# A change to a kernel

A Trainium2 kernel in raw Bass for eight cores. Each change is traced through the code before it is run; then its result is given, and at the end why.

## The inputs

From the reference program:

~~~python
D_MODEL = 1024
BATCH = 2
SEQ = 8192
DEPTH = 1
MEM_LEN = 256
CONV_CH = 512
CONV_WIDTH = 31
N_HEADS = 8
N_KV_HEADS = 2
HEAD_DIM = 64
GQ = N_HEADS // N_KV_HEADS
ATTN_W = N_HEADS * HEAD_DIM
KV_W = N_KV_HEADS * HEAD_DIM
WINDOW = 128
BLOCK = 128
D_MIX = CONV_CH + ATTN_W
D_IN = 2 * CONV_CH + ATTN_W + 2 * KV_W
MEM_HEADS = 4
MEM_HEAD_DIM = D_MODEL // MEM_HEADS
N_GROUPS = 4
EXPERTS_PER_GROUP = 4
N_EXPERTS = N_GROUPS * EXPERTS_PER_GROUP
TOP_K = 2
D_EXPERT = D_MODEL // 2
ALPHA = (2.0 * DEPTH) ** 0.25
BETA = (8.0 * DEPTH) ** -0.25
LN_EPS = 1e-5
kernel_name = 'hybrid_conformer_swa_sink_memory_hmoe'
def setup_inputs(seed: int = 0) -> dict:
    key = jax.random.key(seed)
    ks = jax.random.split(key, 26)
    L = DEPTH
    def nrm(k, shape, scale):
        return jax.random.normal(k, shape, jnp.float32) * scale
    return {
        'x': nrm(ks[0], (BATCH, SEQ, D_MODEL), 1.0),
        'mem': nrm(ks[1], (BATCH, MEM_LEN, D_MODEL), 1.0),
        'w_in': nrm(ks[2], (L, D_MODEL, D_IN), D_MODEL ** -0.5),
        'b_in': nrm(ks[3], (L, D_IN), 0.01),
        'w_dw': nrm(ks[4], (L, CONV_WIDTH, CONV_CH), CONV_WIDTH ** -0.5),
        'b_dw': nrm(ks[5], (L, CONV_CH), 0.01),
        'g_conv_norm': 1.0 + nrm(ks[6], (L, CONV_CH), 0.02),
        'b_conv_norm': nrm(ks[7], (L, CONV_CH), 0.01),
        'attn_sinks': nrm(ks[8], (L, N_HEADS), 0.5),
        'w_out': nrm(ks[9], (L, D_MIX, D_MODEL), BETA * D_MIX ** -0.5),
        'g_ln1': 1.0 + nrm(ks[10], (L, D_MODEL), 0.02),
        'b_ln1': nrm(ks[11], (L, D_MODEL), 0.01),
        'w_mq': nrm(ks[12], (L, D_MODEL, D_MODEL), D_MODEL ** -0.5),
        'w_mkv': nrm(ks[13], (L, D_MODEL, 2 * D_MODEL), D_MODEL ** -0.5),
        'w_mo': nrm(ks[14], (L, D_MODEL, D_MODEL), BETA * D_MODEL ** -0.5),
        'g_ln2': 1.0 + nrm(ks[15], (L, D_MODEL), 0.02),
        'b_ln2': nrm(ks[16], (L, D_MODEL), 0.01),
        'w_group': nrm(ks[17], (L, D_MODEL, N_GROUPS), D_MODEL ** -0.5),
        'b_group': nrm(ks[18], (L, N_GROUPS), 0.01),
        'w_router': nrm(ks[19], (L, N_GROUPS, D_MODEL, EXPERTS_PER_GROUP), D_MODEL ** -0.5),
        'b_router': nrm(ks[20], (L, N_GROUPS, EXPERTS_PER_GROUP), 0.01),
        'w_gate': nrm(ks[21], (L, N_EXPERTS, D_MODEL, D_EXPERT), D_MODEL ** -0.5),
        'w_up': nrm(ks[22], (L, N_EXPERTS, D_MODEL, D_EXPERT), D_MODEL ** -0.5),
        'w_down': nrm(ks[23], (L, N_EXPERTS, D_EXPERT, D_MODEL), BETA * D_EXPERT ** -0.5),
        'g_ln3': 1.0 + nrm(ks[24], (L, D_MODEL), 0.02),
        'b_ln3': nrm(ks[25], (L, D_MODEL), 0.01),
    }
~~~

## The kernel

This version passes the check below. Parts that the changes do not touch are left out, as marked.

~~~python
import numpy as np
from contextlib import ExitStack
import concourse.bass as bass
import concourse.mybir as mybir
from concourse.bass_utils import run_bass_kernel_spmd
F32, BF16 = mybir.dt.float32, mybir.dt.bfloat16
I32, U8, F16 = mybir.dt.int32, mybir.dt.uint8, mybir.dt.float16
ds = bass.ds
AF = mybir.ActivationFunctionType
ALU = mybir.AluOpType
AX = mybir.AxisListType
NCORES = 8
D = 1024
SEQ = 8192
TOK = 2048
NG = 4
GT = 512
HALO = 128
XW = HALO + TOK
# ... lines 20 to 23 left out
NRING = 4
NBLK = 47
EXPB = 24576
class T:
    __slots__ = ("ap", "w", "r", "dsem", "dcnt", "name", "wsame")
    def __init__(self, ap=None, name=""):
        self.ap = ap
        self.w = None
        self.r = {}
        self.dsem = None
        self.dcnt = 0
        self.name = name
# ... lines 36 to 42 left out
class Sched:
    def __init__(self, nc, stack):
# ... lines 45 to 52 left out
        pool = list(self.sem_pool)
# ... lines 54 to 61 left out
    def _collect(self, e, reads, writes):
        deps = {}
        def add(tok, raw):
            if tok is None:
                return
            sem, val = tok
            if sem is e.sem:
                if e.name == "pe":
                    return
            k = sem.name if hasattr(sem, "name") else id(sem)
            k = id(sem)
            if e.observed.get(k, 0) >= val:
                return
            if k not in deps or deps[k][1] < val:
                deps[k] = (sem, val)
        for t in reads:
            add(t.w, True)
        for t in writes:
            add(t.w, False)
            for tok in t.r.values():
                add(tok, False)
        waits = list(deps.values())
        for sem, val in waits:
            e.observed[id(sem)] = val
        return waits
    def op(self, eng, fn, reads=(), writes=(), inc=True, attach=True):
        e = self.engs[eng]
        waits = self._collect(e, reads, writes)
        if inc:
            e.count += 1
            tok = (e.sem, e.count)
        else:
            tok = (e.sem, e.count + 1)
        for t in reads:
            t.r[id(e.sem)] = tok
        for t in writes:
            t.w = tok
            t.r = {}
        esem = e.sem
        can_attach = attach and eng in ("act", "dve", "pool")
        def emit(h):
            ws = list(waits)
            last = ws.pop() if (ws and can_attach) else None
            for sem, val in ws:
                h.wait_ge(sem, val)
            ins = fn(h)
            if last is not None:
                ins._wait_ge(last[0], last[1])
            if inc:
                ins.then_inc(esem, 1)
        e.ops.append(emit)
    def dma(self, queue, out_ap, in_ap, reads=(), writes=(), sem_tile=None, track=True, **kw):
        self.dmaf(queue, lambda h: h.dma_start(out=out_ap, in_=in_ap, **kw), reads, writes, sem_tile, track)
    def dmaf(self, queue, fn, reads=(), writes=(), sem_tile=None, track=True):
        e = self.engs[queue]
        waits = self._collect(e, reads, writes)
        st = sem_tile
        if st.dsem is None:
            st.dsem = self.newsem("d")
        st.dcnt += 1
        tok = (st.dsem, 16 * st.dcnt)
        for t in reads:
            t.r[id(st.dsem)] = tok
        for t in writes:
            t.w = tok
            t.r = {}
        if track:
            self.pending_dma[id(st.dsem)] = tok
        dsem = st.dsem
        def emit(h):
            for sem, val in waits:
                h.wait_ge(sem, val)
            fn(h).then_inc(dsem, 16)
        e.ops.append(emit)
    def wait_all_dma(self, eng="sp"):
# ... lines 137 to 143 left out
    def flush(self):
        self.wait_all_dma("sp")
# ... lines 146 to 154 left out
def build_program():
# ... lines 156 to 158 left out
        return dt(name, list(shape), dtype, kind="ExternalInput").ap()
    xT = din("xT", [D, XW])
    xtok = din("xtok", [TOK, D])
    flag = din("flag", [128, 1])
    memT = din("memT", [D, 256])
    w_in = din("w_in", [D, 1792])
    b_in = din("b_in", [128, 14])
    bv_rep = din("bv_rep", [128, 128])
    wdw = din("wdw", [128, 4 * 31])
    cpar = din("cpar", [128, 12])
    sinks = din("sinks", [128, 4])
    w_out = din("w_out", [D, D])
# ... lines 171 to 175 left out
    b_rt = din("b_rt", [128, 20])
    wexp = din("wexp", [16, 128, 12288])
    masks = din("masks", [128, 3 * 512])
    consts = din("consts", [128, 7 * 128])
    identf = din("identf", [128, 128])
    rconst = din("rconst", [128, 640])
    wbf = dt("wbf", [16 * 128 * 12288], BF16, kind="Internal").ap()
# ... lines 183 to 186 left out
    with ExitStack() as stack:
        S = Sched(nc, stack)
        ec = stack.enter_context
        def sb(name, shape, dtype, st=None):
            return (st or stack).enter_context(nc.sbuf_tensor(name, list(shape), dtype))
        banks = []
# ... lines 193 to 196 left out
        def bank():
            b = banks[bstate["i"] % 8]
            bstate["i"] += 1
            return b
        def mm(out_ap, outT_, lhsT, rhs, reads, start, stop):
            S.op("pe", lambda h: h.matmul(out_ap, lhsT=lhsT, rhs=rhs, start=start, stop=stop),
                 reads=reads, writes=[outT_], inc=stop)
        par_b_in = sb("p_b_in", [128, 14], F32)
        par_cpar = sb("p_cpar", [128, 12], F32)
        par_sinks = sb("p_sinks", [128, 4], F32)
        par_flag = sb("p_flag", [128, 1], F32)
        par_bv = sb("p_bv", [128, 128], F32)
        par_wdw = sb("p_wdw", [128, 4 * 31], F32)
        par_brt = sb("p_brt", [128, 20], F32)
        cst = sb("cst", [128, 7 * 128], BF16)
        idf = sb("idf", [128, 128], F32)
        par_t = T(name="params")
        ident_b = cst[:, 0:128]
        ones0 = cst[:, 128:256]
        ones1 = cst[:, 256:384]
        ones512 = cst[:, 384:512]
# ... lines 218 to 231 stand in the diff
             reads=[par_t], writes=[sinkexp_t])
        lg = sb("lg", [128, 16, 20], F32)
# ... lines 234 to 249 stand in the diff
        def layernorm(z_ap, z_t, nch, ones_ap, outs, tmp, ntok=GT, post=None):
            for c in range(nch):
# ... lines 252 to 300 left out
        def ln_tmps(st, pfx, nch):
# ... lines 302 to 307 left out
            tt_ = sb(pfx + "tt", [128, 2, GT], F32, st)
            return (zb, [T() for _ in range(nch)], z2b, [T() for _ in range(nch)], rstd, T(), nmr, nmr_t,
# ... lines 310 to 331 stand in the diff
            qb = sb("qb", [128, 4, GT], BF16, st)
            qb_t = T()
            kA = sb("kA", [128, 128 + GT], BF16, st)
            kB = sb("kB", [128, 128 + GT], BF16, st)
            kh_t, kb_t = T(), T()
            vz = sb("vz", [128, 5, 2, 128], BF16, st)
            vh_t, vb_t = T(), T()
            sg = sb("sg", [128, 2, GT], F32, st)
            sg_t = [T(), T()]
            yc = sb("yc", [128, 4, GT], F32, st)
            yc_t = [T() for _ in range(4)]
            lt = ln_tmps(st, "c", 4)
            pT = sb("pT", [128, 2, 4, GT], BF16, st)
            pT_t = [[T() for _ in range(4)] for _ in range(2)]
            den = sb("den", [128, 2, 2, GT], F32, st)
# ... lines 347 to 354 stand in the diff
            def mem_kv(n):
                w = wkv[n % 2]
                if n < 2:
                    for c in range(4):
                        pb, pb_t = bank()
# ... lines 360 to 365 left out
                else:
                    for mc in range(2):
                        pb, pb_t = bank()
# ... lines 369 to 371 left out
                        S.op("act", lambda h, pb=pb, mc=mc: h.activation(
                            out=vm[:, mc, (n - 2) * 512:(n - 1) * 512], in_=pb[:, :], func=AF.Copy),
                            reads=[pb_t], writes=[vm_t])
            S.op("pool", lambda h: h.memset(kA[:], 0.0), writes=[kh_t, kb_t])
# ... lines 376 to 483 stand in the diff
                              lambda c, gc=gc: ymix[:, c, gc], lambda c, g=g: ymT[c][g])], lt)
                def scores(b):
# ... lines 486 to 488 left out
                    for kv in range(2):
                        kX = kA if kv == 0 else kB
# ... lines 491 to 537 left out
                for b in range(4):
# ... lines 539 to 541 left out
                    pv(b)
                conv_ln()
# ... lines 544 to 559 stand in the diff
                      writes=[wmq_t[q4]], sem_tile=wmq_t[q4])
            for hf in range(2):
# ... lines 562 to 567 stand in the diff
                S.dma("sp", lng[:, i, :], lnrow[:, i * D:(i + 1) * D].to_broadcast([128, D]), writes=[],
                      sem_tile=lng_t)
# ... lines 570 to 580 stand in the diff
            x1T = sb("x1T", [128, 8, GT], BF16, st)
            x1T_t = T()
            qm = sb("qm", [128, 8, GT], BF16, st)
            qm_t = [T() for _ in range(8)]
# ... lines 585 to 587 left out
            rl_t = [T(), T()]
            x2T = sb("x2T", [128, 2, 8, 128], F32, st)
# ... lines 590 to 600 stand in the diff
                    for s_ in reversed(range(ns)):
                        i = step - s_
                        if 0 <= i < n:
                            stages[s_](i)
            def ln_stages(g, gi):
# ... lines 606 to 622 left out
                def s_d(q):
                    i = (4 * g + q) % NXT
                    S.op("dve", lambda h: h.tensor_tensor(out=xt[:, i, :], in0=xt[:, i, :], in1=lng[:, gi, :],
                                                          op=ALU.mult),
                         reads=[lng_t, xt_t[i]], writes=[xt_t[i]])
# ... lines 628 to 633 stand in the diff
                i = tt % NXT
                for hf in range(2):
# ... lines 636 to 642 stand in the diff
                m = lnst[:, lb + q, :]
                for hf in range(2):
                    S.op("dve", lambda h, hf=hf: h.bn_stats(out=m[:, 6 * hf:6 * hf + 6],
                                                            in_=xt[:, i, hf * 512:(hf + 1) * 512]),
                         reads=[xt_t[i]], writes=[lnst_t[lb + q]])
                S.op("dve", lambda h: h.bn_aggr(out=m[:, 12:14], in_=m[:, 0:12]), reads=[lnst_t[lb + q]],
                     writes=[lnst_t[lb + q]])
                S.op("dve", lambda h: h.tensor_scalar(m[:, 14:15], m[:, 13:14], EPS, None, op0=ALU.add),
                     reads=[lnst_t[lb + q]], writes=[lnst_t[lb + q]])
            def cast_x(g, q):
                i = (4 * g + q) % NXT
                S.op("act", lambda h: h.activation(out=xbf[:, q % 2, :], in_=xt[:, i, :], func=AF.Copy),
                     reads=[xt_t[i]], writes=[xbf_t[q % 2]])
# ... lines 656 to 662 stand in the diff
                    pv_ = pb[:, :].bitcast(BF16)
                    for k in range(8):
# ... lines 665 to 679 left out
            def s3(g):
# ... lines 681 to 708 left out
                for hd in range(4):
                    if hd + 1 < 4:
                        sc(hd + 1)
# ... lines 712 to 718 stand in the diff
                    cast_x(g, q)
                    S.dma("sp", x2b[tt * 128:(tt + 1) * 128, :], xbf[:, q % 2, :], reads=[xbf_t[q % 2]],
                          writes=[x2b_t[q % 2]], sem_tile=xbf_s[q % 2])
                    S.dma("sp", x2f[tt * 128:(tt + 1) * 128, :], xt[:, i, :], reads=[xt_t[i]],
                          writes=[x2f_t[q]], sem_tile=xt_s[q])
                return s_a, fin
            def router(g):
                for q in range(4):
# ... lines 727 to 744 left out
                    pb, pb_t = bank()
                    for k in range(8):
                        mm(pb[:, 0:20], pb_t, x2T[:, b2, k, :], wrt[:, k, :], [x2T_t[b2][k // 4], lng_t],
# ... lines 748 to 754 stand in the diff
                              sem_tile=xt_l[tl % NXT])
            def run1(g):
# ... lines 757 to 761 left out
                s_a, fin = s4(g)
                skew(4, [s_a] + ln_stages(g, 2) + [fin])
# ... lines 764 to 771 stand in the diff
                s3(g)
                if g > 0:
                    router(g - 1)
                run4(g)
# ... lines 776 to 781 stand in the diff
            RB = (nc.sbuf_base + 31) // 32 * 32
# ... lines 783 to 791 stand in the diff
                S.dma("sp", lng3[:, i, :], lnrow[:, (4 + i) * D:(5 + i) * D].to_broadcast([128, D]), writes=[],
                      sem_tile=lng3_t)
            lng3_t.w = (lng3_t.dsem, 16 * lng3_t.dcnt)
            i48 = rc[:, 0:48]
            cj = rc[:, 48:52]
            koff = rc[:, 52:76]
# ... lines 798 to 916 left out
            V = sb("V", [1, 1152], F32, st)
# ... lines 918 to 922 left out
            def vop(fn, writes=()):
                S.op("dve", fn, reads=[V_t, Q_t, rc_t], writes=[V_t] + list(writes))
# ... lines 925 to 934 left out
            vop(lambda h: h.tensor_scalar(VI[:, 0:48], VI[:, 0:48], NRING - 1, None, op0=ALU.bitwise_and))
            vop(lambda h: h.tensor_scalar(slf, VI[:, 0:48], float(EXPB), float(RB), op0=ALU.mult, op1=ALU.add))
# ... lines 937 to 942 stand in the diff
                                                 op0=ALU.add, op1=ALU.add), writes=[tab_t])
            vop(lambda h: h.tensor_copy(out=tabL[:, :, 1], in_=slf), writes=[tab_t])
# ... lines 945 to 948 left out
            loff = bass.RuntimeValue.of_register_unchecked(lregs[0], min_val=0, max_val=15 * 128 * EXPB,
# ... lines 950 to 960 stand in the diff
            def gather_x(b):
                S.dmaf("pool", lambda h: h.indirect_dma_start(
                    out=xg[:, b % 3, :], out_offset=None, in_=x2b[:, :],
                    in_offset=bass.IndirectOffsetOnAxis(ap=idx[:, b:b + 1], axis=0)),
                    reads=[idx_t] + x2b_t, writes=[xg_t[b % 3]], sem_tile=xg_t[b % 3])
            xgT = sb("xgT", [128, 2, 8, 128], BF16, st)
            xgT_t = [T(), T()]
            sgm = sb("sgm", [128, 2, 512], F32, st)
            sgm_t = [T(), T()]
            hx = sb("hx", [128, 2, 512], BF16, st)
# ... lines 971 to 977 left out
            def reg_w(b, lo, hi):
                S.op("pe", lambda h: h.reg_load(pregs[b % 2][lo:hi], tabW[0:1, b, lo:hi]), reads=[tab_t], inc=False)
            def wv(b, k):
                return z8[:, ds(prv[b % 2][k] - RB, 1024)].bitcast(BF16)
            def tx(b):
                pb, pb_t = banks[4]
                pv_ = pb[:, :].bitcast(BF16)
                i = b % 2
                for k in range(8):
                    S.op("pe", lambda h, k=k: h.transpose(out=pv_[:, k * 128:(k + 1) * 128],
                                                          in_=xg[:, b % 3, k * 128:(k + 1) * 128], identity=ident_b),
                         reads=[xg_t[b % 3], cst_t], writes=[pb_t], inc=(k == 7))
# ... lines 990 to 1008 stand in the diff
                pv_ = pb[:, :].bitcast(BF16)
                for k in range(4):
                    S.op("pe", lambda h, k=k: h.transpose(out=pv_[:, k * 128:(k + 1) * 128],
                                                          in_=hx[:, i, k * 128:(k + 1) * 128], identity=ident_b),
                         reads=[hx_t[i], cst_t], writes=[pb_t], inc=(k == 3))
                S.op("dve", lambda h: h.tensor_copy(out=hT[:, i, :], in_=pv_[:, 0:512]),
                     reads=[pb_t], writes=[hT_t[i]])
            def dn(b):
# ... lines 1017 to 1030 left out
                S.dma("sp", Yd[b * 128:(b + 1) * 128, :], yb[:, b % 3, :], reads=yb_t[b % 3], writes=[Y_t[b % 3]],
                      sem_tile=yb_s[b % 3])
# ... lines 1033 to 1035 left out
                gather_x(b)
            reg_w(0, 0, 16)
# ... lines 1038 to 1059 stand in the diff
            zf = sb("zf", [128, NF, D], F32, st)
            zf_l = [T() for _ in range(NF)]
# ... lines 1062 to 1075 left out
            def f_a(t):
                i = t % NF
                S.dma("sp", zf[:, i, :], x2f[t * 128:(t + 1) * 128, :], reads=x2f_t, writes=[zf_t[i]],
                      sem_tile=zf_l[i])
                for c in range(2):
                    S.dmaf("pool", lambda h, c=c: h.indirect_dma_start(
                        out=y12[:, c, i, :], out_offset=None, in_=Yd[:, :],
                        in_offset=bass.IndirectOffsetOnAxis(ap=posi[:, 16 * c + t:16 * c + t + 1], axis=0)),
                        reads=[posi_t] + Y_t, writes=[y12_t[c][i]] + wl_t, sem_tile=y12_t[c][i])
# ... lines 1085 to 1117 left out
            def f_d(t):
# ... lines 1119 to 1125 left out
                S.dma("sp", outp[t * 128:(t + 1) * 128, :], zf[:, i, :], reads=[zf_t[i]], writes=[],
                      sem_tile=zf_s[i])
# ... lines 1128 to 1145 left out
    w_in, b_in = f("w_in")[0], f("b_in")[0]
# ... lines 1147 to 1156 left out
        "bv_rep": np.ascontiguousarray(np.tile(b_in_p[1664:1792][None, :], (128, 1))),
# ... lines 1158 to 1165 left out
    wexp = np.empty((16, 128, 12288), np.float32)
# ... lines 1167 to 1172 left out
    shared["sinks"] = np.ascontiguousarray(np.concatenate([np.tile(sk[None, 0:4], (64, 1)),
                                                           np.tile(sk[None, 4:8], (64, 1))], axis=0))
# ... lines 1175 to 1177 left out
    shared["b_rt"] = np.ascontiguousarray(np.tile(br[None, :], (128, 1)))
# ... lines 1179 to 1186 left out
    on = np.ones((128, 128), np.float32)
# ... lines 1188 to 1190 left out
    rconst = np.zeros((128, 640), np.float32)
# ... lines 1192 to 1202 left out
        halo = x[b, s0 - HALO:s0] if s0 > 0 else np.zeros((HALO, D), np.float32)
# ... lines 1204 to 1209 left out
        m["masks"] = np.ascontiguousarray(np.concatenate([np.tile(m_own, (1, 4)), np.tile(m_prev, (1, 4)),
                                                          np.tile(mf, (1, 4))], axis=1))
# ... lines 1212 to 1225 left out
~~~

## The check

Each version is built for the chip and then run in the instruction-level simulator with its race detector on. The run must end, and the outputs must be finite and agree with the reference within bounds. A version can fail by a data race, a semaphore race, a deadlock, NaN or inf, wrong values, a read of memory that it has not written, or a refusal by the build. The simulator fills memory that was never written with NaN and refuses most reads of bytes that still belong to an earlier tile.

## Change 1, to the kernel above

~~~diff
--- before.py
+++ after.py
@@ -218,14 +218,15 @@
         ones1024 = cst[:, 512:640]
         onesP = cst[:, 640:768]
         umat = cst[:, 768:896]
-        plist = [(par_b_in, b_in, "sp"), (par_cpar, cpar, "sp"), (par_sinks, sinks, "sp"),
-                 (par_flag, flag, "sp"), (par_bv, bv_rep, "sp"), (par_wdw, wdw, "sp"), (par_brt, b_rt, "sp"),
-                 (idf, identf, "sp"), (cst, consts, "pool")]
-        cst_t = T(name="consts")
-        for dst, src, q in plist:
-            S.dma(q, dst[:], src, writes=[], sem_tile=(par_t if q == "sp" else cst_t))
-        par_t.w = (par_t.dsem, 16 * par_t.dcnt)
-        cst_t.w = (cst_t.dsem, 16 * cst_t.dcnt)
+        rc = sb("rc", [128, 640], F32)
+        cst_t, dw_t, rc_t = T(name="consts"), T(name="dw"), T(name="rc")
+        plist = [(idf, identf, dw_t), (par_wdw, wdw, dw_t), (par_b_in, b_in, par_t), (par_cpar, cpar, par_t),
+                 (par_sinks, sinks, par_t), (par_flag, flag, par_t), (par_bv, bv_rep, par_t), (par_brt, b_rt, rc_t),
+                 (rc, rconst, rc_t)]
+        for dst, src, t_ in plist:
+            S.dma("sp", dst[:], src, writes=[], sem_tile=t_)
+        for t_ in (par_t, dw_t, rc_t):
+            t_.w = (t_.dsem, 16 * t_.dcnt)
         sinkexp = sb("sinkexp", [128, 4], F32)
         sinkexp_t = T(name="sinkexp")
         S.op("act", lambda h: h.activation(out=sinkexp[:], in_=par_sinks[:], func=AF.Exp),
@@ -234,16 +235,34 @@
         lg_t = T(name="lg")
         x2b_t = [T(), T()]
         x2f_t = [T() for _ in range(4)]
-        wbf_t = T(name="wbf")
-        def stage_w(e):
-            S.dma("pool", wbf[e * 128 * 12288:(e + 1) * 128 * 12288].rearrange("(p f) -> p f", p=128), wexp[e],
-                  writes=[wbf_t], sem_tile=wbf_t, track=False, max_dma_last_dim=8192)
+        wbf_t = [T(name=f"wbf{i}") for i in range(4)]
+        staged = {"n": 0}
+        def stage(n, after=()):
+            for _ in range(n):
+                i = staged["n"]
+                if i == 48:
+                    return
+                staged["n"] = i + 1
+                e, p = i // 3, i % 3
+                t_ = wbf_t[i % 4]
+                S.dma("pool",
+                      wbf[e * 128 * 12288:(e + 1) * 128 * 12288].rearrange("(p f) -> p f", p=128)[
+                          :, p * 4096:(p + 1) * 4096],
+                      wexp[e, :, p * 4096:(p + 1) * 4096], reads=after, writes=[], sem_tile=t_, track=False,
+                      max_dma_last_dim=8192)
+                t_.w = (t_.dsem, 16 * t_.dcnt)
         mid = ec(ExitStack())
         ymix = sb("ymix", [128, 8, TOK], BF16, mid)
         ymT = [[T(name=f"ym{c}_{g}") for g in range(NG)] for c in range(8)]
         kmT = sb("kmT", [128, 8, 256], BF16, mid)
         kmT_t = T()
         vm = sb("vm", [128, 2, D], BF16, mid)
+        xb = [sb("xb0", [128, 8, GT], BF16, mid)]
+        wkv = [sb("wkv0", [128, 8, 512], BF16, mid)]
+        xb_t = [T() for _ in range(2)]
+        wkv_t = [T() for _ in range(2)]
+        wout = [wkv[0], xb[0]]
+        wout_t = [wkv_t[0], xb_t[0]]
         vm_t = T()
         def colsl(c):
             return slice(c * 128, (c + 1) * 128)
@@ -310,22 +329,22 @@
                     msq, msq_t, tt_, [T() for _ in range(2)])
         with ExitStack() as st:
             win = sb("win", [128, 8, 1792], BF16, st)
-            win_t = T()
+            win_t = [T() for _ in range(7)]
             msk = sb("msk", [128, 3 * 512], BF16, st)
             msk_t = T()
-            S.dma("pool", msk[:], masks, writes=[msk_t], sem_tile=msk_t)
             mask_own = msk[:, 0:512]
             mask_prev = msk[:, 512:1024]
             mask_first = msk[:, 1024:1536]
-            S.dma("pool", win[:], w_in.rearrange("(c p) m -> p c m", p=128), writes=[win_t], sem_tile=win_t)
             diag = sb("diag", [128, 4 * 31, 128], BF16, st)
-            diag_t = T()
-            S.op("dve", lambda h: h.tensor_tensor(
-                out=diag[:, :, :], in0=idf[:, :].unsqueeze(1).to_broadcast([128, 124, 128]),
-                in1=par_wdw[:, :].unsqueeze(2).to_broadcast([128, 124, 128]), op=ALU.mult),
-                reads=[par_t], writes=[diag_t])
-            xb = [sb(f"xb{i}", [128, 8, GT], BF16, st) for i in range(2)]
-            xb_t = [T() for _ in range(2)]
+            diag_t = [T() for _ in range(4)]
+            def build_diag(j):
+                S.op("dve", lambda h: h.tensor_tensor(
+                    out=diag[:, 31 * j:31 * j + 31, :], in0=idf[:, :].unsqueeze(1).to_broadcast([128, 31, 128]),
+                    in1=par_wdw[:, 31 * j:31 * j + 31].unsqueeze(2).to_broadcast([128, 31, 128]), op=ALU.mult),
+                    reads=[dw_t], writes=[diag_t[j]])
+            xb.append(sb("xb1", [128, 8, GT], BF16, st))
+            xh = sb("xh", [128, 8, HALO], BF16, st)
+            xh_t = T()
             hbuf = sb("hbuf", [128, 4, 32 + GT], BF16, st)
             hh_t = [T() for _ in range(4)]
             hb_t = [T() for _ in range(4)]
@@ -347,8 +366,7 @@
             den_t = [[T(), T()], [T(), T()]]
             memb = sb("memb", [128, 8, 256], BF16, st)
             memb_t = T()
-            wkv = [sb(f"wkv{i}", [128, 8, 512], BF16, st) for i in range(2)]
-            wkv_t = [T(), T()]
+            wkv.append(sb("wkv1", [128, 8, 512], BF16, st))
             def load_kv(n):
                 S.dma("pool", wkv[n % 2][:], w_mkv[:, n * 512:(n + 1) * 512].rearrange("(c p) m -> p c m", p=128),
                       writes=[wkv_t[n % 2]], sem_tile=wkv_t[n % 2])
@@ -376,108 +394,119 @@
             S.op("pool", lambda h: h.memset(kB[:], 0.0), writes=[kh_t, kb_t])
             S.op("pool", lambda h: h.memset(vz[:], 0.0), writes=[vh_t, vb_t])
             S.op("pool", lambda h: h.memset(hbuf[:], 0.0), writes=hh_t + hb_t)
-            def load_x(gi, buf):
-                if gi < 0:
-                    src = xT[:, 0:HALO]
-                    dst = xb[buf][:, :, 0:HALO]
-                else:
-                    src = xT[:, HALO + gi * GT: HALO + (gi + 1) * GT]
-                    dst = xb[buf][:, :, :]
-                S.dma("pool", dst, src.rearrange("(c p) t -> p c t", p=128), writes=[xb_t[buf]],
-                      sem_tile=xb_t[buf])
-            def inproj(col0, buf, nt, pb, pb_t):
+            def load_x(gi):
+                src = xT[:, HALO + gi * GT: HALO + (gi + 1) * GT]
+                S.dma("pool", xb[gi % 2][:, :, :], src.rearrange("(c p) t -> p c t", p=128), writes=[xb_t[gi % 2]],
+                      sem_tile=xb_t[gi % 2])
+            def load_win(n):
+                S.dma("pool", win[:, :, n * 256:(n + 1) * 256],
+                      w_in[:, n * 256:(n + 1) * 256].rearrange("(c p) m -> p c m", p=128), writes=[win_t[n]],
+                      sem_tile=win_t[n])
+            def proj(col0, xs, xs_t, lo, hi, pb, pb_t):
                 for k in range(8):
-                    mm(pb[:, :nt], pb_t, win[:, k, col0:col0 + 128], xb[buf][:, k, :nt],
-                       [win_t, xb_t[buf]], k == 0, k == 7)
-            load_x(-1, 0)
-            for gi in range(-1, NG):
-                buf = (gi + 1) % 2
-                nt = HALO if gi < 0 else GT
-                if gi + 1 < NG:
-                    load_x(gi + 1, (gi + 2) % 2)
-                if gi < 0:
-                    S.dma("pool", memb[:], memT.rearrange("(c p) t -> p c t", p=128), writes=[memb_t],
-                          sem_tile=memb_t)
-                else:
-                    if gi == 0:
-                        load_kv(0)
-                    if gi < 3:
-                        load_kv(gi + 1)
-                    stage_w(2 * gi)
-                    stage_w(2 * gi + 1)
-                hoff = 32 + (GT - nt)
-                koff = 128 + (GT - nt)
-                if gi >= 0:
+                    mm(pb[:, :hi - lo], pb_t, win[:, k, col0:col0 + 128], xs[:, k, lo:hi],
+                       [win_t[col0 // 256], xs_t], k == 0, k == 7)
+            def glu(j, xs, xs_t, lo, hi, c0, dst_t):
+                n = hi - lo
+                pa, pa_t = bank()
+                proj(j * 128, xs, xs_t, lo, hi, pa, pa_t)
+                pg, pg_t = bank()
+                proj((4 + j) * 128, xs, xs_t, lo, hi, pg, pg_t)
+                s = j % 2
+                S.op("act", lambda h: h.activation(
+                    out=sg[:, s, :n], in_=pg[:, :n], func=AF.Sigmoid, bias=par_b_in[:, 4 + j:5 + j]),
+                    reads=[pg_t, par_t], writes=[sg_t[s]])
+                S.op("dve", lambda h: h.scalar_tensor_tensor(
+                    out=hbuf[:, j, c0:c0 + n], in0=pa[:, :n], scalar=par_b_in[:, j:j + 1],
+                    in1=sg[:, s, :n], op0=ALU.add, op1=ALU.mult),
+                    reads=[pa_t, sg_t[s], par_t], writes=[dst_t])
+            def kv(xs, xs_t, nt, koff, slot0, k_t, v_t):
+                pk, pk_t = bank()
+                proj(12 * 128, xs, xs_t, 0, nt, pk, pk_t)
+                for lo, kX in ((0, kA), (64, kB)):
+                    S.op("act", lambda h, lo=lo, kX=kX: h.activation(
+                        out=kX[lo:lo + 64, koff:koff + nt], in_=pk[lo:lo + 64, :nt], func=AF.Identity,
+                        bias=par_b_in[lo:lo + 64, 12:13]),
+                        reads=[pk_t, par_t], writes=[k_t])
+                for b in range(nt // 128):
+                    pv, pv_t = bank()
+                    for k in range(8):
+                        mm(pv[:, 0:128], pv_t, xs[:, k, b * 128:(b + 1) * 128], win[:, k, 13 * 128:14 * 128],
+                           [win_t[6], xs_t], k == 0, k == 7)
+                    for q in range(2):
+                        S.op("dve", lambda h, pv=pv, slot=slot0 + b, q=q: h.tensor_tensor(
+                            out=vz[:, slot, q, 64 * q:64 * q + 64], in0=pv[:, 64 * q:64 * q + 64],
+                            in1=par_bv[:, 64 * q:64 * q + 64], op=ALU.add),
+                            reads=[pv_t, par_t], writes=[v_t])
+            def halo():
+                for j in range(4):
+                    glu(j, xh, xh_t, HALO - 32, HALO, 0, hh_t[j])
+                    S.op("pool", lambda h, j=j: h.tensor_scalar(hbuf[:, j, 0:32], hbuf[:, j, 0:32],
+                                                                par_flag[:, 0:1], None, op0=ALU.mult),
+                         reads=[hh_t[j], par_t], writes=[hh_t[j]])
+                kv(xh, xh_t, 128, 0, 0, kh_t, vh_t)
+            load_x(0)
+            for n in (0, 2, 1, 3, 6):
+                load_win(n)
+            S.dma("pool", xh[:], xT[:, 0:HALO].rearrange("(c p) t -> p c t", p=128), writes=[xh_t], sem_tile=xh_t)
+            for n in (4, 5):
+                load_win(n)
+            S.dma("pool", cst[:], consts, writes=[cst_t], sem_tile=cst_t)
+            S.dma("pool", msk[:], masks, writes=[msk_t], sem_tile=msk_t)
+            build_diag(0)
+            build_diag(1)
+            for gi in range(NG):
+                buf = gi % 2
+                nt = GT
+                if gi > 0:
                     for j in range(4):
-                        if gi == 0:
-                            S.op("pool", lambda h, j=j: h.tensor_scalar(hbuf[:, j, 0:32], hbuf[:, j, GT:GT + 32],
-                                                                        par_flag[:, 0:1], None, op0=ALU.mult),
-                                 reads=[hb_t[j], par_t], writes=[hh_t[j]])
-                        else:
-                            S.op("pool", lambda h, j=j: h.tensor_copy(out=hbuf[:, j, 0:32],
-                                                                      in_=hbuf[:, j, GT:GT + 32]),
-                                 reads=[hb_t[j]], writes=[hh_t[j]])
+                        S.op("pool", lambda h, j=j: h.tensor_copy(out=hbuf[:, j, 0:32], in_=hbuf[:, j, GT:GT + 32]),
+                             reads=[hb_t[j]], writes=[hh_t[j]])
                     S.op("pool", lambda h: h.tensor_copy(out=kA[:, 0:128], in_=kA[:, GT:GT + 128]),
                          reads=[kb_t], writes=[kh_t])
                     S.op("pool", lambda h: h.tensor_copy(out=kB[:, 0:128], in_=kB[:, GT:GT + 128]),
                          reads=[kb_t], writes=[kh_t])
                     S.op("pool", lambda h: h.tensor_copy(out=vz[:, 0, :, :], in_=vz[:, 4, :, :]),
                          reads=[vb_t], writes=[vh_t])
+                if gi + 1 < NG:
+                    load_x(gi + 1)
+                if gi == 0:
+                    S.dma("pool", memb[:], memT.rearrange("(c p) t -> p c t", p=128), writes=[memb_t],
+                          sem_tile=memb_t)
+                    load_kv(0)
+                if gi < 3:
+                    load_kv(gi + 1)
+                else:
+                    for hf in range(2):
+                        S.dma("pool", wout[hf][:], w_out[:, hf * 512:(hf + 1) * 512].rearrange(
+                            "(c p) m -> p c m", p=128), writes=[wout_t[hf]], sem_tile=wout_t[hf])
+                stage(1 if gi == 0 else 2)
                 for j in range(4):
-                    pa, pa_t = bank()
-                    inproj(j * 128, buf, nt, pa, pa_t)
-                    pg, pg_t = bank()
-                    inproj((4 + j) * 128, buf, nt, pg, pg_t)
-                    s = j % 2
-                    S.op("act", lambda h, j=j, s=s, pg=pg, nt=nt: h.activation(
-                        out=sg[:, s, :nt], in_=pg[:, :nt], func=AF.Sigmoid, bias=par_b_in[:, 4 + j:5 + j]),
-                        reads=[pg_t, par_t], writes=[sg_t[s]])
-                    S.op("dve", lambda h, j=j, s=s, pa=pa, nt=nt, hoff=hoff: h.scalar_tensor_tensor(
-                        out=hbuf[:, j, hoff:hoff + nt], in0=pa[:, :nt], scalar=par_b_in[:, j:j + 1],
-                        in1=sg[:, s, :nt], op0=ALU.add, op1=ALU.mult),
-                        reads=[pa_t, sg_t[s], par_t], writes=[hb_t[j]])
-                if gi >= 0:
-                    for j in range(4):
-                        pq, pq_t = bank()
-                        inproj((8 + j) * 128, buf, nt, pq, pq_t)
-                        S.op("act", lambda h, j=j, pq=pq: h.activation(
-                            out=qb[:, j, :], in_=pq[:, :], func=AF.Identity, bias=par_b_in[:, 8 + j:9 + j]),
-                            reads=[pq_t, par_t], writes=[qb_t])
-                pk, pk_t = bank()
-                inproj(12 * 128, buf, nt, pk, pk_t)
-                S.op("act", lambda h, pk=pk, nt=nt, koff=koff: h.activation(
-                    out=kA[0:64, koff:koff + nt], in_=pk[0:64, :nt], func=AF.Identity, bias=par_b_in[0:64, 12:13]),
-                    reads=[pk_t, par_t], writes=[kb_t])
-                S.op("act", lambda h, pk=pk, nt=nt, koff=koff: h.activation(
-                    out=kB[64:128, koff:koff + nt], in_=pk[64:128, :nt], func=AF.Identity,
-                    bias=par_b_in[64:128, 12:13]),
-                    reads=[pk_t, par_t], writes=[kb_t])
-                nblk = nt // 128
-                for b in range(nblk):
-                    slot = 1 + b + (4 - nblk)
-                    pv, pv_t = bank()
-                    for k in range(8):
-                        mm(pv[:, 0:128], pv_t, xb[buf][:, k, b * 128:(b + 1) * 128], win[:, k, 13 * 128:14 * 128],
-                           [win_t, xb_t[buf]], k == 0, k == 7)
-                    S.op("dve", lambda h, pv=pv, slot=slot: h.tensor_tensor(
-                        out=vz[:, slot, 0, 0:64], in0=pv[:, 0:64], in1=par_bv[:, 0:64], op=ALU.add),
-                        reads=[pv_t, par_t], writes=[vb_t])
-                    S.op("dve", lambda h, pv=pv, slot=slot: h.tensor_tensor(
-                        out=vz[:, slot, 1, 64:128], in0=pv[:, 64:128], in1=par_bv[:, 64:128], op=ALU.add),
-                        reads=[pv_t, par_t], writes=[vb_t])
-                if gi < 0:
-                    continue
+                    glu(j, xb[buf], xb_t[buf], 0, GT, 32, hb_t[j])
+                    if gi == 0 and j < 2:
+                        build_diag(2 + j)
+                kv(xb[buf], xb_t[buf], GT, 128, 1, kb_t, vb_t)
+                for j in range(4):
+                    pq, pq_t = bank()
+                    proj((8 + j) * 128, xb[buf], xb_t[buf], 0, GT, pq, pq_t)
+                    S.op("act", lambda h, j=j, pq=pq: h.activation(
+                        out=qb[:, j, :], in_=pq[:, :], func=AF.Identity, bias=par_b_in[:, 8 + j:9 + j]),
+                        reads=[pq_t, par_t], writes=[qb_t])
+                if gi == 0:
+                    halo()
                 g = gi
                 gc = slice(g * GT, (g + 1) * GT)
                 def conv_chunk(j):
                     pc, pc_t = bank()
                     for tap in range(31):
                         mm(pc[:, :], pc_t, diag[:, j * 31 + tap, :], hbuf[:, j, 2 + tap:2 + tap + GT],
-                           [diag_t, hh_t[j], hb_t[j]], tap == 0, tap == 30)
+                           [diag_t[j], hh_t[j], hb_t[j]], tap == 0, tap == 30)
                     S.op("act", lambda h, j=j, pc=pc: h.activation(
                         out=yc[:, j, :], in_=pc[:, :], func=AF.Identity, bias=par_cpar[:, j:j + 1]),
                         reads=[pc_t, par_t], writes=[yc_t[j]])
                     ln_pre(lambda c: yc[:, c, :], lambda c: yc_t[c], j, lt)
+                    if j < 3:
+                        stage(1, [yc_t[j]])
                 def conv_ln():
                     ln_post(lambda c: yc[:, c, :], lambda c: yc_t[c], 4, ones512,
                             [(AF.Silu, lambda c: par_cpar[:, 4 + c:5 + c], lambda c: par_cpar[:, 8 + c:9 + c], [],
@@ -544,16 +573,10 @@
                 mem_kv(gi)
             S.flush()
         with ExitStack() as st:
-            wout = sb("wout", [128, 8, D], BF16, st)
             wmq = sb("wmq", [128, 8, D], BF16, st)
             wmo = sb("wmo", [128, 8, D], BF16, st)
-            wout_t = [T() for _ in range(2)]
             wmq_t = [T() for _ in range(4)]
             wmo_t = [T() for _ in range(2)]
-            for hf in range(2):
-                S.dma("pool", wout[:, :, hf * 512:(hf + 1) * 512],
-                      w_out[:, hf * 512:(hf + 1) * 512].rearrange("(c p) m -> p c m", p=128),
-                      writes=[wout_t[hf]], sem_tile=wout_t[hf])
             for q4 in range(4):
                 S.dma("pool", wmq[:, :, q4 * 256:(q4 + 1) * 256],
                       w_mq[:, q4 * 256:(q4 + 1) * 256].rearrange("(c p) m -> p c m", p=128),
@@ -562,6 +585,17 @@
                 S.dma("pool", wmo[:, :, hf * 512:(hf + 1) * 512],
                       w_mo[:, hf * 512:(hf + 1) * 512].rearrange("(c p) m -> p c m", p=128),
                       writes=[wmo_t[hf]], sem_tile=wmo_t[hf])
+            NXT = 12
+            xt = sb("xt", [128, NXT, D], F32, st)
+            xt_l = [T() for _ in range(NXT)]
+            xt_t = [T() for _ in range(NXT)]
+            xt_s = [T() for _ in range(4)]
+            def load_xt(g):
+                for q in range(4):
+                    tt = 4 * g + q
+                    S.dma("sp", xt[:, tt % NXT, :], xtok[tt * 128:(tt + 1) * 128, :], writes=[xt_t[tt % NXT]],
+                          sem_tile=xt_l[tt % NXT])
+            load_xt(0)
             lng = sb("lng", [128, 4, D], F32, st)
             lng_t = T()
             for i in range(4):
@@ -570,11 +604,8 @@
             wrt = sb("wrt", [128, 8, 20], F32, st)
             S.dma("sp", wrt[:], w_rt.rearrange("p (c n) -> p c n", c=8), writes=[], sem_tile=lng_t)
             lng_t.w = (lng_t.dsem, 16 * lng_t.dcnt)
-            NXT = 12
-            xt = sb("xt", [128, NXT, D], F32, st)
-            xt_l = [T() for _ in range(NXT)]
-            xt_t = [T() for _ in range(NXT)]
-            xt_s = [T() for _ in range(4)]
+            load_xt(1)
+            load_xt(2)
             xbf = sb("xbf", [128, 2, D], BF16, st)
             xbf_t = [T(), T()]
             xbf_s = [T(), T()]
@@ -590,11 +621,6 @@
             x2T_t = [[T(), T()], [T(), T()]]
             lnst = sb("lnst", [128, 8, 20], F32, st)
             lnst_t = [T() for _ in range(8)]
-            for g in range(NG - 1):
-                for q in range(4):
-                    tt = 4 * g + q
-                    S.dma("sp", xt[:, tt % NXT, :], xtok[tt * 128:(tt + 1) * 128, :], writes=[xt_t[tt % NXT]],
-                          sem_tile=xt_l[tt % NXT])
             def skew(n, stages):
                 ns = len(stages)
                 for step in range(n + ns - 1):
@@ -628,6 +654,8 @@
                     S.op("pool", lambda h: h.tensor_tensor(out=xt[:, i, :], in0=xt[:, i, :], in1=lng[:, gi + 1, :],
                                                            op=ALU.add),
                          reads=[lng_t, xt_t[i]], writes=[xt_t[i]])
+                    if g > 0 or gi > 0:
+                        stage(1)
                 return [s_b, s_c, s_d]
             def ln_a(g, q, lb, lhs, wt, wt_t, rd):
                 tt = 4 * g + q
@@ -636,7 +664,7 @@
                     pb, pb_t = bank()
                     hs = slice(hf * 512, (hf + 1) * 512)
                     for k in range(8):
-                        mm(pb[:, :], pb_t, lhs(k), wt[:, k, hs], [wt_t[hf]] + rd(k), k == 0, k == 7)
+                        mm(pb[:, :], pb_t, lhs(k), wt(hf)[:, k, :], [wt_t[hf]] + rd(k), k == 0, k == 7)
                     S.op("dve", lambda h, pb=pb, hs=hs: h.scalar_tensor_tensor(
                         out=xt[:, i, hs], in0=xt[:, i, hs], scalar=ALPHA, in1=pb[:, :], op0=ALU.mult, op1=ALU.add),
                         reads=[pb_t, xt_t[i]], writes=[xt_t[i]])
@@ -656,7 +684,7 @@
             def s1(g):
                 def s_a(q):
                     c0 = (4 * g + q) * 128
-                    ln_a(g, q, 0, lambda k: ymix[:, k, c0:c0 + 128], wout, wout_t, lambda k: [ymT[k][g]])
+                    ln_a(g, q, 0, lambda k: ymix[:, k, c0:c0 + 128], lambda hf: wout[hf], wout_t, lambda k: [ymT[k][g]])
                 def fin(q):
                     cast_x(g, q)
                     pb, pb_t = bank()
@@ -712,7 +740,8 @@
                     pvh(hd)
             def s4(g):
                 def s_a(q):
-                    ln_a(g, q, 4, lambda k: qm[:, k, q * 128:(q + 1) * 128], wmo, wmo_t, lambda k: [qm_t[k]])
+                    ln_a(g, q, 4, lambda k: qm[:, k, q * 128:(q + 1) * 128],
+                         lambda hf: wmo[:, :, hf * 512:(hf + 1) * 512], wmo_t, lambda k: [qm_t[k]])
                 def fin(q):
                     tt = 4 * g + q
                     i = tt % NXT
@@ -748,7 +777,7 @@
                            k == 0, k == 7)
                     S.op("dve", lambda h, pb=pb, tt=tt: h.tensor_tensor(out=lg[:, tt, :], in0=pb[:, 0:20],
                                                                         in1=par_brt[:, :], op=ALU.add),
-                         reads=[pb_t, par_t], writes=[lg_t])
+                         reads=[pb_t, rc_t], writes=[lg_t])
                     if g == 0:
                         tl = 4 * (NG - 1) + q
                         S.dma("sp", xt[:, tl % NXT, :], xtok[tl * 128:(tl + 1) * 128, :], writes=[xt_t[tl % NXT]],
@@ -764,8 +793,6 @@
             run1(0)
             tr1(0)
             for g in range(NG):
-                stage_w(8 + 2 * g)
-                stage_w(9 + 2 * g)
                 if g + 1 < NG:
                     run1(g + 1)
                 s2(g)
@@ -776,6 +803,7 @@
                 if g + 1 < NG:
                     tr1(g + 1)
             router(NG - 1)
+            stage(48)
             S.flush()
         mid.close()
         with ExitStack() as st:
@@ -783,9 +811,10 @@
             ring = sb("ring", [128, NRING, 12288], BF16, st)
             z8 = nc.alloc_sbuf_tensor_at("sb8", [128, NRING * EXPB], U8, offset=RB)
             wl_t = [T() for _ in range(NRING)]
-            rc = sb("rc", [128, 640], F32, st)
-            rc_t = T()
-            S.dma("sp", rc[:], rconst, writes=[rc_t], sem_tile=rc_t)
+            wsrc = wbf.bitcast(U8)
+            for r in range(NRING):
+                S.dma("sp", ring[:, r, :], wbf[r * 128 * 12288:(r + 1) * 128 * 12288].rearrange("(p f) -> p f", p=128),
+                      reads=wbf_t, writes=[wl_t[r]], sem_tile=wl_t[r])
             lng3 = sb("lng3", [128, 2, D], F32, st)
             lng3_t = T()
             for i in range(2):
@@ -937,6 +966,12 @@
             vop(lambda h: h.tensor_tensor(out=tabW[:], in0=slf.unsqueeze(2).to_broadcast([1, 48, 24]),
                                           in1=koff[0:1, :].unsqueeze(1).to_broadcast([1, 48, 24]), op=ALU.add),
                 writes=[tab_t])
+            vop(lambda h: h.scalar_tensor_tensor(out=of1, in0=rks, scalar=-1.0, in1=Ev, op0=ALU.add,
+                                                 op1=ALU.is_equal))
+            vop(lambda h: h.scalar_tensor_tensor(out=of1, in0=Ev, scalar=float(NRING), in1=of1, op0=ALU.is_lt,
+                                                 op1=ALU.mult))
+            vop(lambda h: h.tensor_tensor(out=of1, in0=chg, in1=of1, op=ALU.mult))
+            vop(lambda h: h.tensor_tensor(out=chg, in0=chg, in1=of1, op=ALU.subtract))
             vop(lambda h: h.scalar_tensor_tensor(out=of1, in0=Ev, scalar=float(128 * EXPB), in1=chg,
                                                  op0=ALU.mult, op1=ALU.mult))
             vop(lambda h: h.scalar_tensor_tensor(out=tabL[:, :, 0], in0=chg, scalar=-1.0, in1=of1,
@@ -950,11 +985,10 @@
                                                            guaranteed_mod_val=0, out_of_modulus=1024)
             ldst = bass.RuntimeValue.of_register_unchecked(lregs[1], min_val=RB, max_val=RB + (NRING - 1) * EXPB,
                                                            guaranteed_mod_val=0, out_of_modulus=32)
-            wsrc = wbf.bitcast(U8)
             def load_w(b):
                 S.op("sp", lambda h: h.reg_load(lregs, tabL[0:1, b, 0:2]), reads=[tab_t], inc=False)
                 S.dma("sp", z8[:, ds(ldst - RB, EXPB)], wsrc[ds(loff, 128 * EXPB)].rearrange("(p f) -> p f", p=128),
-                      reads=[wbf_t], writes=[wl_t[b % NRING]], sem_tile=wl_t[b % NRING],
+                      reads=wbf_t, writes=wl_t if b < NRING else [wl_t[b % NRING]], sem_tile=wl_t[b % NRING],
                       bounds_check="skip_entire_dma")
             xg = sb("xg", [128, 3, D], BF16, st)
             xg_t = [T() for _ in range(3)]
@@ -990,19 +1024,20 @@
                 S.op("act", lambda h: h.activation(out=xgT[:, i, :, :].rearrange("p a b -> p (a b)"), in_=pv_[:, :],
                                                    func=AF.Copy),
                      reads=[pb_t], writes=[xgT_t[i]])
-            def gu(b):
+            def gu(b, half):
                 i = b % 2
-                for half in range(2):
-                    pb, pb_t = banks[2 * i + half]
-                    for k in range(8):
-                        S.op("pe", lambda h, k=k, pb=pb, half=half: h.matmul(
-                            pb[:, :], lhsT=xgT[:, i, k, :], rhs=wv(b, 8 * half + k), start=k == 0, stop=k == 7),
-                            reads=[xgT_t[i], wl_t[b % NRING]], writes=[pb_t], inc=(k == 7))
-                S.op("act", lambda h: h.activation(out=sgm[:, i, :], in_=banks[2 * i][0][:, :], func=AF.Silu),
-                     reads=[banks[2 * i][1]], writes=[sgm_t[i]])
-                S.op("dve", lambda h: h.tensor_tensor(out=hx[:, i, :], in0=sgm[:, i, :], in1=banks[2 * i + 1][0][:, :],
-                                                      op=ALU.mult),
-                     reads=[sgm_t[i], banks[2 * i + 1][1]], writes=[hx_t[i]])
+                pb, pb_t = banks[2 * i + half]
+                for k in range(8):
+                    S.op("pe", lambda h, k=k, pb=pb, half=half: h.matmul(
+                        pb[:, :], lhsT=xgT[:, i, k, :], rhs=wv(b, 8 * half + k), start=k == 0, stop=k == 7),
+                        reads=[xgT_t[i], wl_t[b % NRING]], writes=[pb_t], inc=(k == 7))
+                if half == 0:
+                    S.op("act", lambda h: h.activation(out=sgm[:, i, :], in_=pb[:, :], func=AF.Silu),
+                         reads=[pb_t], writes=[sgm_t[i]])
+                else:
+                    S.op("dve", lambda h: h.tensor_tensor(out=hx[:, i, :], in0=sgm[:, i, :], in1=pb[:, :],
+                                                          op=ALU.mult),
+                         reads=[sgm_t[i], pb_t], writes=[hx_t[i]])
             def ht(b):
                 i = b % 2
                 pb, pb_t = banks[5]
@@ -1038,22 +1073,22 @@
             tx(0)
             for b in range(NBLK + 1):
                 if b < NBLK:
-                    gu(b)
+                    gu(b, 0)
+                if b >= 1:
+                    reg_w(b - 1, 16, 24)
+                    ht(b - 1)
+                if b < NBLK:
+                    gu(b, 1)
                     if b + 1 < NBLK:
                         reg_w(b + 1, 0, 16)
-                if b >= 1:
-                    ht(b - 1)
-                if b >= 1:
-                    reg_w(b - 1, 16, 24)
-                if b + 1 < NBLK:
-                    tx(b + 1)
-                    if b + 3 < NBLK:
-                        gather_x(b + 3)
+                        tx(b + 1)
+                        if b + 3 < NBLK:
+                            gather_x(b + 3)
                 if b >= 1:
                     dn(b - 1)
                     if b - 1 + NRING < NBLK:
                         load_w(b - 1 + NRING)
-            NF = 4
+            NF = 6
             y12 = ring[:, 0:2, :].rearrange("p a b -> p (a b)").bitcast(F32)[:, 0:2 * NF * D].rearrange(
                 "p (c i d) -> p c i d", c=2, i=NF)
             y12_t = [[T() for _ in range(NF)] for _ in range(2)]
~~~

### Trace

1. Hunks in order.
 - Parameters: split over `par_t`, `dw_t`, `rc_t`; `rc` becomes global (2560 B).
 - Staging: `stage_w` becomes `stage(n, after)`, 48 pieces over four `wbf_t` tiles, `writes=[]`.
 - `mid`: `xb0` and `wkv0` move there and double as `wout`.
 - Phase 1: `win_t` in 7 parts, `diag_t` in 4, new `xh`, `glu`/`kv`/`halo`; `conv_chunk` gains `stage(1, [yc_t[j]])`.
 - Phase 2: `wout` removed, `xt` loads earlier, `wt(hf)`, `stage(1)` in `s_d`, `b_rt` under `rc_t`.
 - Phase 3: ring preload, `of1`/`chg` edits, `load_w` writing all `wl_t` for b < 4, `gu` by halves, loop order, `NF = 6`.

2. Parameters. `dw_t` has 2 DMAs, `par_t` 5, `rc_t` 2; each `t_.w` is the total (32, 80, 32), so no wait uses a partial count. `idf` is now under `dw_t`. Can a later PE reader that names `par_t` miss it? `build_diag` on DVE waits `dw_t`, and the PE waits `diag_t` before any convolution, so later PE work follows the load. `par_brt` is read under `rc_t`. This closes.

3. `win_t[col0 // 256]`: columns 0..3 give 0,0,1,1; gates 4..7 give 2,2,3,3; q gives 4,4,5,5; 12 and 13 give 6. All seven parts are loaded, and 7 * 256 = 1792.

4. Halo. `glu(j, xh, xh_t, HALO - 32, HALO, 0, hh_t[j])` writes `hbuf[:, j, 0:32]` from tokens 96..127; Pool then scales by `par_flag` under `hh_t[j]`. The convolution reads `hh_t[j]` and is recorded after `halo()`. `kv(xh, xh_t, 128, 0, 0, ...)` fills `kA`/`kB` 0:128 and `vz` slot 0. At gi = 1 the copies take 512:544, 512:640 and slot 4, which gi = 0 wrote. Closures bind per call. This closes.

5. Aliases. At gi = 3, `wout[0]` = `wkv[0]`: its last reader is `mem_kv(2)`, on `wkv_t[0]`. `wout[1]` = `xb[0]`: its last reader is gi = 2, while gi = 3 uses `xb[1]`. Both loads carry the reused tile in `writes`, so they wait for the PE. Shapes are both [128, 8, 512], as `wt(hf)[:, k, :]` expects.

6. Phase 1 space, bytes: `mid` 32768+4096+4096+8192+8192 = 57344. Phase tiles apart from `ln_tmps`: 28672+3072+31744+8192+2048+4352+4096+2560+2560+4096+8192+8192+8192+4096+8192 = 128256. Printed globals: about 7372. Zb, z2b and two F32 rows are not all printed; with `tt_` a plausible 16384. Sum 209356 against about 208 KiB. The deciding sizes are partly left out, so no refusal is shown.

7. Staging, data side. Each piece writes a distinct 4096-column range of `wbf`; phase 1 issues 4+5+5+5 = 19, and `stage(48)` ends at 48. Each semaphore gets 12 DMAs, total 192, and the ring preloads wait on all four totals. The data are complete before they are read.

8. Staging, semaphore side. `stage` passes `reads=after, writes=[]`. In the old form `writes=[wbf_t]` made each DMA wait for the one before, through `add(t.w, False)`; that wait is gone. Can two DMAs of one semaphore be in flight? Piece i uses `wbf_t[i % 4]`. At gi = 0: `stage(1)` is piece 0, then j = 0,1,2 issue pieces 1,2,3. At gi = 1 `stage(2)` issues 4 and 5. Piece 5 shares `wbf_t[1]` with piece 1, and nothing on Pool waits for piece 1: the copies wait for PE, `load_x(2)` for `xb_t[0]`, `load_kv(2)` for `wkv_t[0]`.

9. Does any wait use an intermediate value? For pieces 6, 10 and the rest in phase 2, `after` is empty and only the total is awaited. For piece 1, `reads=[yc_t[0]]` runs `t.r[id(st.dsem)] = tok`, with tok = (`wbf_t[1]`'s semaphore, 16). The next writer of `yc_t[0]`, the `act` op of `conv_chunk(0)` at gi = 1 if no omitted `ln_post` line writes it earlier, collects `add(tok, False)` and waits that semaphore >= 16. Piece 5 precedes it in program order on Pool and is free to be in flight.

10. So ACT's wait for 16 can be met by some increments of piece 1 and some of piece 5. The Trainium skill's DMA page states this case: two DMAs in flight on one semaphore let a later one's early engine completions fill the count, and completion is not FIFO. The same holds for `yc_t[1]` (pieces 2 and 6) and `yc_t[2]` (pieces 3 and 7), since piece 6 only waits for the gi = 1 `yc_t[0]`. An earlier `yc` write in `ln_post` would move the wait to gi = 0, still with nothing making Pool wait for it by name. No bytes are harmed, because the DMA does not read `yc`; the ambiguity is in the semaphore itself.

11. Is the pattern present elsewhere? `lng_t` and `par_t` share a semaphore among several DMAs but wait only for the total. `xbf_s`, `yb_s` and `xt_s` name a written tile, so each waits for its predecessor. The intermediate wait is new.

12. Ring. Preloads set `wl_t[r]` to 16. `load_w(0)` writes all of `wl_t`, so it waits four preloads; `load_w(1..3)` each wait the previous. `gu(0)` reads `wl_t[0]`, whose token is the semaphore of `load_w(3)` at 32, by which time all have landed. `chg` is cleared only where `rks - 1 == Ev` and `Ev < 4`, so slot Ev holds expert Ev if the slot is `(rks - 1) & 3`; that line is left out.

13. Block loop. `pregs[b % 2]` entries 0:16 for b + 1 and 16:24 for b - 1 are disjoint in one set; `dn(b - 1)` follows its own `reg_w`. `ht(b - 1)` uses bank 5, `tx` bank 4, `gu` banks 0..3, all tracked. Removed order between `ht` and `reg_w` costs nothing.

14. `NF = 6`: `y12` takes 2 * 6 * 1024 * 4 = 49152 bytes, exactly two slots of 24576. `zf` grows by 8 KiB; the total cannot be formed.

15. Weighing. Data flow, aliases and banks close. What remains is the `yc_t` wait at 16 on a semaphore that a second unfinished DMA also raises; it occurs in program order at gi = 1, before any later stage. Whether the detector treats DMAs on one queue as ordered is unknown, which leaves room for a pass; the space total is a lesser doubt. The forecast is a semaphore race on a `wbf_t` semaphore.

Verdict before the run: it fails with a semaphore race (chance of passing: 42 in 100).

### Result

The version failed with a semaphore race.

~~~text
SemaphoreRace: Activation (I-2086) waits for semaphore $124 s24 >= 16, which can be met by Pool (I-187) (incremented it to 16) and also by Pool (I-213) (incremented it to 32): on hardware the wait may pass after either.
~~~

## Trying a fix

Steps 8 to 10 found it: s24 is likely `wbf_t[1]`'s semaphore, I-187 piece 1, I-213 piece 5, and I-2086 the `yc_t[0]` write. Every piece must wait for its own tile's predecessor; `writes=[t_]` supplies that for all four tiles and keeps the rotation.

~~~diff
--- before.py
+++ after.py
@@ -249,5 +249,5 @@
                       wbf[e * 128 * 12288:(e + 1) * 128 * 12288].rearrange("(p f) -> p f", p=128)[
                           :, p * 4096:(p + 1) * 4096],
-                      wexp[e, :, p * 4096:(p + 1) * 4096], reads=after, writes=[], sem_tile=t_, track=False,
+                      wexp[e, :, p * 4096:(p + 1) * 4096], reads=after, writes=[t_], sem_tile=t_, track=False,
                       max_dma_last_dim=8192)
                 t_.w = (t_.dsem, 16 * t_.dcnt)
~~~

Pool now waits for 16 before piece 5 is issued, so its increment follows the one that Activation counts; pieces 6, 7 and later ones are ordered likewise. The wait concerns a DMA already issued, so no cycle arises, and no space or count changes. A second fault in the left-out lines, in the space total or in the ring's skipped loads, could still show; a pass is more likely. Chance of passing: 80 in 100.

The patched version read memory that it had not written, or went out of bounds.

~~~text
RuntimeError: Attempt to read data for sbuf tensor sb8_5052 (id: 57) accessed memory that's potentially conflicting with
  - ring (line 191, 
~~~

### A second try, on top of the first

The run no longer reports the semaphore race; another fault that it hid now shows. The message says that a read of `sb8_5052`, which is `z8`, met bytes held by `ring`, allocated at line 191, the return in `sb`; the rest is cut. The change's preload writes `ring[:, r, :]`, while `wv` reads the same bytes through `z8`, 1024 at a time. Previously `load_w` filled every slot through `z8`. Now the cleared `chg` entries make it skip slots already preloaded, so likely the first matmul of `gu(0, 0)` reads bytes whose last writer is `ring`. The preload has to write through `z8`: slot r is `r * EXPB` to `(r + 1) * EXPB`, because 12288 BF16 elements are 24576 bytes. `wsrc` gives the matching source. `y12` writes and reads through `ring`, so it stays.

~~~diff
--- before.py
+++ after.py
@@ -814,5 +814,6 @@
             wsrc = wbf.bitcast(U8)
             for r in range(NRING):
-                S.dma("sp", ring[:, r, :], wbf[r * 128 * 12288:(r + 1) * 128 * 12288].rearrange("(p f) -> p f", p=128),
+                S.dma("sp", z8[:, r * EXPB:(r + 1) * EXPB],
+                      wsrc[r * 128 * EXPB:(r + 1) * 128 * EXPB].rearrange("(p f) -> p f", p=128),
                       reads=wbf_t, writes=[wl_t[r]], sem_tile=wl_t[r])
             lng3 = sb("lng3", [128, 2, D], F32, st)
~~~

Preload, `load_w` and `wv` now all use `z8`, so a skipped load leaves bytes that the matmul may read. Source and target are both U8 with 128 rows of 24576 bytes, the shape that `load_w` already moves, and the waits are unchanged. The left-out slot arithmetic behind `chg`, or the sixth `NF` slot later, could still give a new fault; a pass is more likely. Chance of passing: 80 in 100.

The patched version passed the check.

The runs bear out both causes; the version was not run on a chip. The first hunk alone did not pass, and the second was not run alone. `writes=[t_]` adds more order than needed: Pool now also waits in phase 2. "Every piece must wait" is false: dropping the reader token would do. `reads=after` still leaves it on `yc_t`, a place to mend. The `z8` hunk likely moves the same bytes to the same place; if so, it only quiets the simulator's check and changes nothing that a chip would do. `RB` is computed just before `ring` is allocated, but the address that the allocator gives `ring` is not printed.

## Why change 1 failed

For a wait for at least a count, a further increment is safe when it is ordered after the wait or after the increments that the wait counted. In the earlier passing kernel `writes=[wbf_t]` serialised the staging DMAs, and none named `yc_t`.

The second fault has its own rule: the simulator refuses most reads through one tensor of bytes that still belong to another. Before the change `load_w` wrote the expert weights and `wv` read them through the same `z8`.

By the code the staging DMA reads `wexp`, never `yc`, so the early wait would guard no bytes: only the checker objects.

The trace in hindsight. The forecast was right. Steps 8 to 10 decided it: the missing order between pieces, the false reader token on `yc_t`, and the wait for 16. Step 9 is false in "For pieces 6, 10 and the rest in phase 2, `after` is empty": piece 6 is issued in phase 1 at gi = 1, j = 0, with `[yc_t[0]]`, and leaves a token of 32 on it. Piece 10 does have an empty `after`, but belongs to phase 1 at gi = 2; phase 2 starts at piece 19.

Step 12 followed the ring's waits but not the two names of its bytes, so step 15's "Data flow, aliases and banks close" is false for the simulator: the preload wrote `ring` and `wv` read `z8`.

The results settle step 15's doubts: the completion increments of two Pool DMAs on one queue do not count as ordered, and the build found space. Step 6 guessed the omitted `ln_tmps` sizes, step 12 left a slot line open, and step 10's remark on `ln_post` rests on omitted lines. The patched version's pass shows that the values agree, not what the slot line says.

To carry over. When a tile is added to a DMA's `reads` only to time its issue, check what token that leaves on the tile, and whether a later wait on it is for an intermediate count of a semaphore that a second unordered DMA also raises. Where two tensors name the same bytes, check that each read goes through the one that last wrote them.
